# A change to a kernel

A Trainium2 kernel in Tile. Each change is traced through the code before it is run; then its result is given, and at the end why.

## The inputs

From the reference program:

~~~python
D_MODEL = 1024
BATCH = 1
SEQ = 256
DEPTH = 1
CONV_CH = 512
CONV_KERNEL = 31
ATTN_HEADS = 4
ATTN_HEAD_DIM = 64
ATTN_V_DIM = 2 * ATTN_HEAD_DIM
ATTN_WIDTH = ATTN_HEADS * ATTN_V_DIM
MIX_WIDTH = CONV_CH + ATTN_WIDTH
IN_COLS = 2 * CONV_CH + 3 * ATTN_WIDTH
N_EXPERTS = 32
TOP_K = 4
D_FF = D_MODEL
SWIGLU_LIMIT = 7.0
SWIGLU_ALPHA = 1.702
Q_BLOCK = 128
ROW_BLOCK = 256
N_MOD = 6
EPS = 1e-5
kernel_name = "hymba_conformer_diffattn_moe_adaln"
_drawn_inputs = setup_inputs
def setup_inputs(seed: int = 0) -> dict:
    key = jax.random.key(seed)
    ks = jax.random.split(key, 24)
    L, D, E = DEPTH, D_MODEL, N_EXPERTS
    n = lambda k, shape, s: jax.random.normal(k, shape, jnp.float32) * s
    return {
        "x": n(ks[0], (BATCH, SEQ, D), 1.0),
        "c": n(ks[1], (BATCH, D), 1.0),
        "w_ada": n(ks[2], (L, D, N_MOD * D), 0.5 * D ** -0.5),
        "b_ada": n(ks[3], (L, N_MOD * D), 0.02),
        "norm1_g": 1.0 + n(ks[4], (L, D), 0.02),
        "w_in": n(ks[5], (L, D, IN_COLS), D ** -0.5),
        "q_norm_g": 1.0 + n(ks[6], (L, ATTN_HEAD_DIM), 0.02),
        "k_norm_g": 1.0 + n(ks[7], (L, ATTN_HEAD_DIM), 0.02),
        "lambda_q1": n(ks[8], (L, ATTN_HEAD_DIM), 0.1),
        "lambda_k1": n(ks[9], (L, ATTN_HEAD_DIM), 0.1),
        "lambda_q2": n(ks[10], (L, ATTN_HEAD_DIM), 0.1),
        "lambda_k2": n(ks[11], (L, ATTN_HEAD_DIM), 0.1),
        "subln_g": 1.0 + n(ks[12], (L, ATTN_V_DIM), 0.02),
        "conv_w": n(ks[13], (L, CONV_KERNEL, CONV_CH), CONV_KERNEL ** -0.5),
        "conv_b": n(ks[14], (L, CONV_CH), 0.02),
        "conv_ln_g": 1.0 + n(ks[15], (L, CONV_CH), 0.02),
        "conv_ln_b": n(ks[16], (L, CONV_CH), 0.02),
        "w_out": n(ks[17], (L, MIX_WIDTH, D), MIX_WIDTH ** -0.5),
        "norm2_g": 1.0 + n(ks[18], (L, D), 0.02),
        "w_router": n(ks[19], (L, D, E), D ** -0.5),
        "b_router": n(ks[20], (L, E), 0.01),
        "w_gate_up": n(ks[21], (L, E, D, 2 * D_FF), D ** -0.5),
        "b_gate_up": n(ks[22], (L, E, 2 * D_FF), 0.02),
        "w_down": n(ks[23], (L, E, D_FF, D), D_FF ** -0.5),
        "b_down": n(jax.random.fold_in(key, 99), (L, E, D), 0.02),
    }
def setup_inputs(seed=0):
    import zlib
    import numpy as np
    out = dict(_drawn_inputs(seed))
    spreads = {}
    factors = {'norm1_g': 6.111,
     'q_norm_g': 8.0,
     'k_norm_g': 8.0,
     'lambda_q1': 3.524,
     'lambda_k1': 8.0,
     'lambda_q2': 8.0,
     'subln_g': 7.83,
     'conv_b': 8.0,
     'conv_ln_g': 8.0,
     'conv_ln_b': 8.0,
     'norm2_g': 3.878,
     'b_router': 4.593,
     'b_gate_up': 8.0,
     'b_down': 8.0}
    for name, (base, spread) in spreads.items():
        noise = np.random.default_rng([zlib.crc32(name.encode()), seed]).standard_normal(out[name].shape)
        drawn = base * np.exp(spread * noise) if base else spread * noise
        out[name] = __import__('jax').numpy.asarray(drawn.astype(out[name].dtype))
    for name, factor in factors.items():
        out[name] = (out[name] * factor).astype(out[name].dtype)
    return out
~~~

## The kernel

This version passes the check below.

~~~python
import concourse.bass as bass
import concourse.tile as tile
from concourse import mybir
F32 = mybir.dt.float32
BF = mybir.dt.bfloat16
I32 = mybir.dt.int32
AF = mybir.ActivationFunctionType
OP = mybir.AluOpType
AX = mybir.AxisListType
ET = mybir.EngineType
PSUM = bass.MemoryType.PSUM
T = 256
NT = 2
KD = 8
NE = 32
EPS = 1e-5
LAM0 = 0.2
SLOPES = [2.0 ** (-2 * (h + 1)) for h in range(4)]
PC = {}
_n = 0
for _name, _w in (("c", 8), ("n1", 8), ("n2", 8), ("bada", 48), ("cw", 124), ("cb", 4), ("lg", 4), ("lb", 4),
                  ("qg", 1), ("kg", 1), ("sg", 1), ("lam", 256), ("br", 32), ("wr", 256)):
    PC[_name] = (_n, _n + _w)
    _n += _w
NPAR = _n
def hybrid_layer(tc, xT_d, par_d, ada_d, win_d, wout_d, bgu_d, bdn_d, wgu_d, wdn_d, out_d):
    nc = tc.nc
    V, A, G, TE = nc.vector, nc.scalar, nc.gpsimd, nc.tensor
    opened = []
    def pool(**kw):
        p = tc.tile_pool(reuse_waits="tile", **kw)
        r = p.__enter__()
        opened.append((r, p))
        return r
    def close(r):
        i = [j for j, (a, _) in enumerate(opened) if a is r][0]
        opened.pop(i)[1].__exit__(None, None, None)
    cp = pool(name="keep", bufs=1, side="left")
    ringA = pool(name="ringA", bufs=8, side="left")
    ringW = pool(name="ringW", bufs=4, side="left")
    mid = pool(name="mid", bufs=1, side="left")
    early = pool(name="early", bufs=1, side="right")
    order = tc.manual_schedule(engines={ET.PE, ET.DVE, ET.Activation, ET.SP, ET.Pool})
    order.__enter__()
    par = mid.tile([128, NPAR], F32, name="par")
    nc.sync.dma_start(par, par_d)
    xT = cp.tile([128, KD, T], F32, name="xT")
    def load_x(q):
        nc.sync.dma_start(xT[:, 2 * q:2 * q + 2], xT_d[:, 2 * q:2 * q + 2])
    def pc(name, i=None, j=None):
        a, b = PC[name]
        if i is None:
            return par[:, a:b]
        return par[:, a + i:a + (i + 1 if j is None else j)]
    def chunk(src, pl=ringA):
        t = pl.tile([128, 2048], F32, name="w")
        nc.sync.dma_start(t, src)
        return t
    ADA, WI, WO = {}, {}, {}
    def load_ada(s, q):
        ADA[s, q] = chunk(ada_d[s, q])
    pad = early.tile([128, 4, T + 31], F32, name="pad")
    acc = early.tile([128, 4, T], F32, name="acc")
    mean512 = early.tile([128, 128], F32, name="mean512")
    lp = early.tile([128, 2, 64], F32, name="lp")
    qT = early.tile([128, 4, T], F32, name="qT")
    kT = early.tile([128, 4, T], F32, name="kT")
    alibi = early.tile([128, 4, NT, T], BF, name="alibi")
    bgu = early.tile([128, 512], F32, name="s8")
    vt = early.tile([128, NT, 512], F32, name="vt")
    dist = early.tile([128, NT, T], F32, name="sqq")
    def load_in(q):
        WI[0, q] = chunk(win_d[q], ringW)
    def load_w(w):
        for c in range(2):
            WI[w, c] = chunk(win_d[2 + 2 * w + c])
    load_ada(1, 0)
    load_x(0)
    load_in(0)
    load_x(1)
    load_ada(1, 1)
    load_x(2)
    load_x(3)
    load_in(1)
    load_ada(0, 0)
    load_ada(1, 2)
    load_in(2)
    load_ada(1, 3)
    load_in(3)
    for q in range(1, 4):
        load_ada(0, q)
    load_w(1)
    load_ada(4, 0)
    load_ada(4, 1)
    for i in range(4):
        nc.sync.dma_start(bgu[32 * i:32 * i + 32], bgu_d[:, 512 * i:512 * i + 512])
    load_w(2)
    load_ada(4, 2)
    load_ada(4, 3)
    for s in (3, 2):
        for q in range(4):
            load_ada(s, q)
        if s == 3:
            load_w(3)
    dgrid = mid.tile([128, 128], I32, name="dgrid")
    G.iota(dgrid, pattern=[[1, 128]], base=0, channel_multiplier=-1)
    iota = cp.tile([128, T], F32, name="iota")
    G.iota(iota, pattern=[[1, T]], base=1, channel_multiplier=0, allow_small_or_imprecise_dtypes=True)
    G.iota(dist, pattern=[[-128, NT], [1, T]], base=0, channel_multiplier=-1,
           allow_small_or_imprecise_dtypes=True)
    def rms_scale(ss, n, width, tag, between=lambda: None):
        m, r, t, u = [(cp if tag == "2" and i == 1 else mid).tile([128, width], I32 if i == 2 else F32, name=x + tag)
                      for i, x in enumerate(("rm", "rr", "rsi", "rsu"))]
        V.tensor_scalar(m, ss, 1.0 / n, EPS, op0=OP.mult, op1=OP.add)
        between()
        V.tensor_scalar(t, m.bitcast(I32), -0.5, 1597463007.0, op0=OP.mult, op1=OP.add)
        y = t.bitcast(F32)
        for i in range(3):
            V.tensor_tensor(u, y, y, OP.mult)
            between()
            V.scalar_tensor_tensor(u, u, -0.5, m, op0=OP.mult, op1=OP.mult)
            between()
            V.scalar_tensor_tensor(r if i == 2 else y, u, 1.5, y, op0=OP.add, op1=OP.mult)
            between()
        return r
    zero = mid.tile([128, 512], BF, name="zero")
    V.memset(zero, 0.0)
    identf = cp.tile([128, 128], F32, name="identf")
    V.tensor_scalar(identf, dgrid, 0.0, None, op0=OP.is_equal)
    V.memset(mean512, 1.0 / 512)
    V.memset(pad[:, :, 0:15], 0.0)
    V.memset(pad[:, :, 15 + T:], 0.0)
    fold = mid.tile([128, 32], F32, name="fold")
    V.tensor_add(fold, identf[:, 0:32], identf[:, 32:64])
    V.tensor_add(fold, fold, identf[:, 64:96])
    V.tensor_add(fold, fold, identf[:, 96:128])
    cwp = mid.tile([128, 4, 32], F32, name="cwp")
    V.memset(cwp[:, :, 31:], 0.0)
    quad = mid.tile([128, 1], F32, name="quad")
    V.memset(quad, 0.0)
    for i in range(4):
        V.memset(quad[32 * i:32 * i + 1], 1.0)
    ps_c = pool(name="ps_c", bufs=1, space=PSUM, side="right")
    ps_v = pool(name="ps_v", bufs=1, space=PSUM, side="left")
    rb = ps_c.tile([128, T], F32, name="rb")
    pcr = [ps_c.tile([128, 512], F32, name=f"cr{i}") for i in range(2)]
    for i in range(8):
        TE.matmul(pcr[i % 2], zero[:, 0:128], zero, start=True, stop=True)
    cs = mid.tile([128, KD], F32, name="cs")
    A.activation(cs, pc("c"), AF.Sigmoid)
    V.tensor_mul(cs, cs, pc("c"))
    V.tensor_copy(cwp[:, :, 0:31], pc("cw").rearrange("p (j i) -> p j i", i=31))
    crow = mid.tile([128, 1024], F32, name="crow")
    for h in range(2):
        for k in range(4):
            TE.transpose(pcr[h][:, k * 128:k * 128 + 128], cs[:, 4 * h + k:4 * h + k + 1].to_broadcast([128, 128]),
                         identf)
    for h in range(2):
        A.activation(crow[:, 512 * h:512 * h + 512], pcr[h], AF.Copy)
    modT = cp.tile([128, 6, KD], F32, name="modT")
    pcw = ps_c.tile([128, 4, 32], F32, name="ss")
    cwq = cwp.rearrange("p j (g s) -> p (j g) s", s=4)
    for b in range(4):
        for i in range(4):
            TE.matmul(pcw[32 * i:32 * i + 32, b], identf[:, 32 * b:32 * b + 32], cwq[:, :, i], start=True, stop=True)
    cwr = mid.tile([128, 4, 4, 8], F32, name="cwr")
    A.activation(cwr.rearrange("p b j g -> p b (j g)"), pcw, AF.Copy)
    fold_w = {}
    def make_folds(i):
        fold_w[i] = ringW.tile([128, 2048], F32, name="w")
        V.tensor_tensor(fold_w[i].rearrange("p (n b c) -> p n b c", b=4, c=32),
                        fold[:, None, None, :].to_broadcast([128, 16, 4, 32]),
                        cwr[:, :, 2 * i:2 * i + 2].rearrange("p b j g -> p (j g) b")[:, :, :, None]
                        .to_broadcast([128, 16, 4, 32]), OP.mult)
    def mod(s, q, halves=(0, 1)):
        for i in halves:
            w = ADA[s, q][:, i * 1024:i * 1024 + 1024]
            V.scalar_tensor_tensor(w, w, 1.0, crow, op0=OP.mult, op1=OP.mult,
                                   accum_out=modT[:, s, 2 * q + i:2 * q + i + 1])
        if 1 not in halves:
            return
        m = modT[:, s, 2 * q:2 * q + 2]
        V.tensor_add(m, m, pc("bada", 8 * s + 2 * q, 8 * s + 2 * q + 2))
    a1 = mid.tile([128, KD], F32, name="a1")
    hT = early.tile([128, KD, T], F32, name="hT")
    def scale1(q):
        ks = slice(2 * q, 2 * q + 2)
        V.scalar_tensor_tensor(a1[:, ks], modT[:, 1, ks], 1.0, pc("n1", 2 * q, 2 * q + 2), op0=OP.add, op1=OP.mult)
        k = 2 * q
        V.tensor_scalar(hT[:, k], xT[:, k], a1[:, k:k + 1], None, op0=OP.mult)
        A.activation(hT[:, k + 1], xT[:, k + 1], AF.Copy, scale=a1[:, k + 1:k + 2])
    def squares1(q):
        A.activation((qT, kT)[q // 2][:, q % 2 * 2:q % 2 * 2 + 2], xT[:, 2 * q:2 * q + 2], AF.Square)
    def sum1():
        ssr = ps_c.tile([128, T], F32, name="ss")
        for k in range(KD):
            g = k % 4 * 32
            TE.matmul(ssr[g:g + 32], mean512[:, 0:32], (qT, kT)[k // 4][:, k % 4], start=k < 4, stop=k > 3)
        ssrow = mid.tile([128, T], F32, name="ssrow")
        A.activation(ssrow, ssr, AF.Copy)
        return ssrow
    def sum2(row):
        ss1 = ps_c.tile([128, NT], F32, name="ss")
        for t in range(NT):
            TE.matmul(ss1[:, t:t + 1], row[:, t * 128:t * 128 + 128], quad, start=True, stop=True)
        return ss1
    def finish_h(q):
        ks = slice(2 * q, 2 * q + 2)
        V.tensor_mul(hT[:, ks], hT[:, ks], rbs[:, None, :].to_broadcast([128, 2, T]))
        for k in range(2 * q, 2 * q + 2):
            if k % 2 or q == 1:
                A.activation(hT[:, k], hT[:, k], AF.Identity, bias=modT[:, 0, k:k + 1])
            else:
                V.tensor_scalar(hT[:, k], hT[:, k], modT[:, 0, k:k + 1], None, op0=OP.add)
    pcv = [ps_v.tile([128, 2, T], F32, name=f"cv{j}") for j in range(4)]
    def conv_in(q, j):
        for g in range(2):
            for kk in range(2):
                k = 2 * q + kk
                o = kk * 1024 + g * 512 + j * 128
                TE.matmul(pcv[j][:, g], WI[0, q][:, o:o + 128], hT[:, k], start=k == 0 and g == 0,
                          stop=k == KD - 1, skip_group_check=True)
    JS = (2, 3, 1, 0)
    XS = {}
    def spread(j):
        XS[j] = ringW.tile([128, 2048], F32, name="w")[:, :4 * (T + 28)].rearrange("p (b t) -> p b t", b=4)
        for b in range(4):
            for i in range(4):
                G.dma_start(XS[j][32 * i:32 * i + 32, b], pad[32 * b:32 * b + 32, j, i:i + T + 28])
    xs2 = early.tile([128, 2, 4, T + 28], F32, name="xs")
    def spread_copies(b):
        for i in range(4):
            A.activation(xs2[32 * i:32 * i + 32, :, b], pad[32 * b:32 * b + 32, 0:2, i:i + T + 28], AF.Copy)
        if b == 3:
            for j in range(2):
                XS[j] = xs2[:, j]
    def conv(j):
        pcn = ps_s.tile([128, T], F32, name="pc")
        for g in range(8):
            for b in range(4):
                o = (j % 2 * 8 + g) * 128 + b * 32
                TE.matmul(pcn[32 * b:32 * b + 32], fold_w[j // 2][:, o:o + 32], XS[j][:, b, 4 * g:4 * g + T],
                          start=g == 0, stop=g == 7)
        A.activation(acc[:, j], pcn, AF.Identity, bias=pc("cb", j))
    tiny = mid.tile([128, 1], F32, name="tiny")
    def table(f):
        A.activation(tiny, identf[:, 0:1], f)
    a2 = cp.tile([128, KD], F32, name="a2")
    wr = mid.tile([128, KD, NE], F32, name="wr")
    b3 = cp.tile([96, 2048], BF, name="b3")
    identb = mid.tile([128, 128], BF, name="identb")
    before = mid.tile([128, 128], BF, name="before")
    onesb = mid.tile([128, 128], BF, name="onesb")
    ehot = cp.tile([96, NE], BF, name="ehot")
    eh = early.tile([96, 3, NE], F32, name="eh")
    lam = mid.tile([128, 2], F32, name="lam")
    gq8 = mid.tile([128, 1], F32, name="gq8")
    sg8 = mid.tile([128, 1], F32, name="sg8")
    for i in range(6):
        TE.matmul(pcr[i % 2], zero[:, 0:128], zero, start=True, stop=True)
    mod(1, 0)
    scale1(0)
    for q in range(4):
        squares1(q)
    mod(1, 1)
    scale1(1)
    for j in JS:
        conv_in(0, j)
    row = sum1()
    for j in JS[:2]:
        conv_in(1, j)
    ss1 = sum2(row)
    mod(0, 0)
    mod(1, 2)
    scale1(2)
    for j in JS[2:]:
        conv_in(1, j)
    A.activation(dist, dist, AF.Abs)
    for h in range(2):
        A.activation(alibi[:, h], dist, AF.Copy, scale=-SLOPES[h])
    r1 = rms_scale(ss1, 2, NT, "1")
    for j in JS[:2]:
        conv_in(2, j)
    mod(1, 3)
    scale1(3)
    for j in JS[2:]:
        conv_in(2, j)
    for t in range(NT):
        TE.transpose(rb[:, t * 128:t * 128 + 128], r1[:, t:t + 1].to_broadcast([128, 128]), identf)
    rbs = mid.tile([128, T], F32, name="ssrow")
    A.activation(rbs, rb, AF.Copy)
    for j in JS:
        conv_in(3, j)
    for h in range(2, 4):
        A.activation(alibi[:, h], dist, AF.Copy, scale=-SLOPES[h])
    for q in range(1, 4):
        mod(0, q)
    for q in range(3):
        finish_h(q)
    mv = [ps_c.tile([128, 512], F32, name=f"cr{n}") for n in range(2)]
    for n in range(2):
        for k in range(KD):
            g = k % 4 * 32
            o = k % 2 * 1024 + n * 512
            TE.matmul(mv[n][g:g + 32], modT[:, 0, k:k + 1].to_broadcast([128, 32]), WI[0, k // 2][:, o:o + 512],
                      start=k < 4, stop=k > 3)
    mvs = early.tile([128, 2, 512], F32, name="osb")
    for n in range(2):
        A.activation(mvs[:, n], mv[n], AF.Copy)
    finish_h(3)
    table(AF.Sigmoid)
    for j in JS:
        V.tensor_mul(pcv[j], pcv[j], rbs[:, None, :].to_broadcast([128, 2, T]))
    bias8 = mid.tile([128, 8], F32, name="bias8")
    def shifts():
        pb = ps_q.tile([128, 512], F32, name="pq", bufs=4)[:, :8]
        for n in range(2):
            for j in range(4):
                TE.matmul(pb[:, 4 * n + j:4 * n + j + 1], mvs[:, n, j * 128:j * 128 + 128], quad, start=True, stop=True)
        V.tensor_copy(bias8, pb)
    def glu(j):
        sg = early.tile([128, T], F32, name="qn", bufs=2)
        A.activation(sg, pcv[j][:, 1], AF.Sigmoid, bias=bias8[:, 4 + j:5 + j])
        V.scalar_tensor_tensor(pad[:, j, 15:15 + T], pcv[j][:, 0], bias8[:, j:j + 1], sg, op0=OP.add, op1=OP.mult)
    close(ps_c)
    ps_q = pool(name="ps_q", bufs=1, space=PSUM, side="right")
    mixT = mid.tile([128, KD, T], F32, name="mixT")
    pall = early.tile([128, 8, T], F32, name="s8")
    osb = early.tile([128, 8, 128], F32, name="osb")
    PQ, SQ = {}, {}
    def proj(w, t, ks=range(KD)):
        if (w, t) not in PQ:
            PQ[w, t] = ps_q.tile([128, 512], F32, name="pq", bufs=4)
        for k in ks:
            TE.matmul(PQ[w, t], hT[:, k, t * 128:t * 128 + 128],
                      WI[1 + w, k // 4][:, (k % 4) * 512:(k % 4) * 512 + 512], start=k == 0, stop=k == KD - 1)
    def head_squares(w, t):
        if t == 0:
            SQ[w] = mid.tile([128, NT, 8], F32, name=f"sq{w}")
        sq = early.tile([128, 512], F32, name="sqq")
        A.activation(sq, PQ[w, t], AF.Square)
        V.tensor_reduce(SQ[w][:, t], sq.rearrange("p (g i) -> p g i", i=64), axis=AX.X, op=OP.add)
    def head_norm(w):
        r = rms_scale(SQ[w].rearrange("p a b -> p (a b)"), 64, 16, f"q{w}")
        for t in range(NT):
            qn = early.tile([128, 8, 64], F32, name="qn", bufs=2)
            V.tensor_mul(qn, PQ[w, t].rearrange("p (g i) -> p g i", i=64),
                         r[:, 8 * t:8 * t + 8, None].to_broadcast([128, 8, 64]))
            PQ[w, t] = qn
    def head_turn(w, t):
        qn = PQ[w, t]
        tp = ps_s.tile([128, 4, 128], F32, name="pt", bufs=2)
        for h in range(4):
            TE.transpose(tp[:, h], qn[:, 2 * h:2 * h + 2].rearrange("p a b -> p (a b)"), identf)
        ts = slice(t * 128, t * 128 + 128)
        A.activation((qT, kT)[w][:, :, ts], tp, AF.Copy, scale=(gq8, pc("kg"))[w])
    SC, SM = {}, {}
    def scores(h, tag):
        SC[h] = sp = [(ps_q if tag == "pq" else ps_s).tile([128, NT, T], F32, name=tag, bufs=4 if tag == "pq" else 2)
                      for c in range(2)]
        for t in range(NT):
            for c in range(2):
                cs_ = slice(64 * c, 64 * c + 64)
                TE.matmul(sp[c][:, t], qT[cs_, h, t * 128:t * 128 + 128], kT[cs_, h], start=t == 0, stop=False,
                          skip_group_check=True)
        for c in range(2):
            TE.matmul(sp[c], identb, alibi[:, h], start=False, stop=True, skip_group_check=True)
    def softmax(h):
        sp = SC.pop(h)
        nm = early.tile([128, 2, NT], F32, name="nm", bufs=2)
        for c in range(2):
            V.tensor_reduce(nm[:, c], sp[c], axis=AX.X, op=OP.max, negate=True)
        p1 = early.tile([128, NT, T], F32, name="qn", bufs=2)
        sm = early.tile([128, 2, NT], F32, name="smx", bufs=2)
        for c in range(2):
            for t in range(NT):
                A.activation(p1[:, t] if c else pall[:, 2 * h + t], sp[c][:, t], AF.Exp, bias=nm[:, c, t:t + 1],
                             accum_out=sm[:, c, t:t + 1])
        SM[h] = p1, sm
    def difference(h):
        p1, sm = SM.pop(h)
        V.reciprocal(sm, sm)
        V.tensor_mul(sm[:, 1], sm[:, 1], nlam.to_broadcast([128, NT]))
        for t in range(NT):
            p0 = pall[:, 2 * h + t]
            V.tensor_scalar(p0, p0, sm[:, 0, t:t + 1], None, op0=OP.mult)
            V.scalar_tensor_tensor(p0, p1[:, t], sm[:, 1, t:t + 1], p0, op0=OP.mult, op1=OP.add)
    PO = {}
    def turn_p(h):
        pt = ps_s.tile([128, 2, NT, 128], F32, name="pc")
        for u in range(2):
            for kt in range(NT):
                TE.transpose(pt[:, u, kt], pall[:, 2 * h + u, kt * 128:kt * 128 + 128], identf)
        A.activation(pall[:, 2 * h:2 * h + 2], pt.rearrange("p a b c -> p a (b c)"), AF.Copy)
    def attend(u):
        h = u // 2
        if u % 4 == 0:
            PO[u // 4] = ps_s.tile([128, 4, 128], F32, name="po")
        po = PO[u // 4][:, u % 4]
        for kt in range(NT):
            TE.matmul(po, pall[:, u, kt * 128:kt * 128 + 128], vt[:, kt, h * 128:h * 128 + 128], start=kt == 0, stop=kt == NT - 1)
    OQ = {}
    def head_squares_out(i):
        OQ[i] = early.tile([128, 4, 128], F32, name="sqq")
        A.activation(OQ[i], PO[i], AF.Square)
    def head_out(i, **kw):
        sq = OQ[i]
        ss = mid.tile([128, 4], F32, name="sso", bufs=2)
        V.tensor_reduce(ss, sq, axis=AX.X, op=OP.add)
        ro = rms_scale(ss, 128, 4, f"o{i}", **kw)
        V.tensor_mul(osb[:, 4 * i:4 * i + 4], PO[i], ro[:, :, None].to_broadcast([128, 4, 128]))
    def head_mix(h):
        pt = ps_s.tile([128, NT, 128], F32, name="pt", bufs=2)
        for t in range(NT):
            TE.transpose(pt[:, t], osb[:, 2 * h + t], identf)
        A.activation(mixT[:, 4 + h], pt.rearrange("p a b -> p (a b)"), AF.Copy, scale=sg8)
    first, second = range(4), range(4, KD)
    proj(0, 0, range(2))
    shifts()
    for j in JS:
        glu(j)
    close(ps_v)
    ps_s = pool(name="ps_s", bufs=1, space=PSUM, side="left")
    proj(0, 0, range(2, KD))
    make_folds(1)
    spread(2)
    spread(3)
    mod(4, 0)
    head_squares(0, 0)
    spread_copies(0)
    V.tensor_scalar(identb, dgrid, 0.0, None, op0=OP.is_equal)
    V.tensor_scalar(before, dgrid, 0.0, None, op0=OP.is_gt)
    V.memset(onesb, 1.0)
    V.tensor_scalar(gq8, pc("qg"), 0.125, None, op0=OP.mult)
    V.tensor_scalar(sg8, pc("sg"), 1.0 - LAM0, None, op0=OP.mult)
    p3 = early.tile([128, 3, 512], BF, name="osb")
    A.activation(p3[:, 0], bgu, AF.Copy)
    V.tensor_sub(bgu, bgu, p3[:, 0])
    mod(4, 1)
    A.activation(p3[:, 1], bgu, AF.Copy)
    V.tensor_sub(bgu, bgu, p3[:, 1])
    proj(0, 1)
    head_squares(0, 1)
    head_norm(0)
    A.activation(p3[:, 2], bgu, AF.Copy)
    for k in range(3):
        for i in range(4):
            G.dma_start(b3[32 * k:32 * k + 32, 512 * i:512 * i + 512], p3[32 * i:32 * i + 32, k])
    spread_copies(1)
    make_folds(0)
    mod(4, 2)
    proj(1, 0)
    head_squares(1, 0)
    for t in range(NT):
        head_turn(0, t)
    spread_copies(2)
    mod(4, 3)
    V.scalar_tensor_tensor(a2, modT[:, 4], 1.0, pc("n2"), op0=OP.add, op1=OP.mult)
    V.tensor_mul(wr, pc("wr").rearrange("p (k e) -> p k e", e=NE), a2[:, :, None].to_broadcast([128, KD, NE]))
    for i in range(2):
        V.tensor_mul(lp[:, i], pc("lam", 128 * i, 128 * i + 64), pc("lam", 128 * i + 64, 128 * i + 128))
    V.tensor_reduce(lam, lp, axis=AX.X, op=OP.add)
    for i in range(3):
        V.tensor_scalar(eh[:, i], dgrid[:96, :NE], -32.0 * i, None, op0=OP.is_equal)
    V.tensor_add(eh[:, 0], eh[:, 0], eh[:, 1])
    V.tensor_add(ehot, eh[:, 0], eh[:, 2])
    proj(1, 1)
    spread_copies(3)
    head_squares(1, 1)
    head_norm(1)
    conv(2)
    conv(3)
    mod(3, 0)
    mod(3, 1)
    for t in range(NT):
        head_turn(1, t)
    PQ[2, 0] = ps_q.tile([128, 512], F32, name="pq", bufs=4)
    PQ[2, 1] = ps_q.tile([128, 512], F32, name="pq", bufs=4)
    scores(0, "pq")
    A.activation(lam, lam, AF.Exp)
    nlam = mid.tile([128, 1], F32, name="nlam")
    V.tensor_sub(nlam, lam[:, 1:2], lam[:, 0:1])
    V.tensor_scalar(nlam, nlam, -LAM0, None, op0=OP.add)
    conv(1)
    softmax(0)
    mod(3, 2)
    mod(3, 3)
    mod(2, 0)
    mod(2, 1)
    conv(0)
    load_ada(5, 0)
    load_ada(5, 1)
    for i in range(2):
        WO[i] = [chunk(wout_d[i, c], ringW) for c in range(2)]
    load_ada(5, 2)
    load_ada(5, 3)
    mu = ps_s.tile([128, T], F32, name="po")
    for j in JS:
        TE.matmul(mu, mean512, acc[:, j], start=j == JS[0], stop=j == JS[-1])
    scores(1, "pt")
    V.tensor_sub(acc, acc, mu[:, None, :].to_broadcast([128, 4, T]))
    sqc = early.tile([128, 4, T + 31], F32, name="pad")
    A.activation(sqc[:, :, :T], acc, AF.Square)
    proj(2, 0, first)
    vsr = ps_s.tile([128, T], F32, name="po")
    for j in range(4):
        TE.matmul(vsr[32 * j:32 * j + 32], mean512[:, 0:32], sqc[:, j, :T], start=True, stop=True)
    vrow = mid.tile([128, T], F32, name="ssrow")
    A.activation(vrow, vsr, AF.Copy)
    softmax(1)
    difference(0)
    mod(2, 2)
    proj(2, 0, second)
    A.activation(vt[:, 0], PQ[2, 0], AF.Copy)
    vs = ps_s.tile([128, 2], F32, name="po")
    for t in range(NT):
        TE.matmul(vs[:, t:t + 1], vrow[:, t * 128:t * 128 + 128], quad, start=True, stop=True)
    rv = rms_scale(vs, 1, NT, "c")
    difference(1)
    table(AF.Sigmoid)
    proj(2, 1, first)
    rbc = ps_s.tile([128, T], F32, name="po")
    for t in range(NT):
        TE.transpose(rbc[:, t * 128:t * 128 + 128], rv[:, t:t + 1].to_broadcast([128, 128]), identf)
    for j in range(4):
        V.tensor_mul(acc[:, j], acc[:, j], rbc)
        A.activation(sqc[:, j, :T], acc[:, j], AF.Sigmoid, scale=pc("lg", j), bias=pc("lb", j))
    turn_p(0)
    for j in range(4):
        A.activation(acc[:, j], acc[:, j], AF.Identity, scale=pc("lg", j), bias=pc("lb", j))
    mod(2, 3)
    proj(2, 1, second)
    A.activation(vt[:, 1], PQ[2, 1], AF.Copy)
    for j in range(4):
        V.tensor_mul(mixT[:, j], acc[:, j], sqc[:, j, :T])
    table(AF.Exp)
    turn_p(1)
    scores(2, "pq")
    scores(3, "pt")
    for u in range(4):
        attend(u)
    softmax(2)
    head_squares_out(0)
    softmax(3)
    difference(2)
    head_out(0)
    po4 = []
    def next_po():
        po4.append(ps_q.tile([128, 2, T], F32, name="pq", bufs=4))
    def out_proj(d, i, ks, first=False, last=False):
        for k in ks:
            o = (k % 2) * 1024 + d * 128
            TE.matmul(po4[d // 2][:, d % 2], WO[i][k // 2][:, o:o + 128], mixT[:, 4 * i + k],
                      start=first and k == 0 and d % 2 == 0, stop=last and k == 3, skip_group_check=True)
    next_po()
    for d in (0, 1):
        out_proj(d, 0, range(4), True)
    turn_p(2)
    difference(3)
    next_po()
    for d in (2, 3):
        out_proj(d, 0, range(4), True)
    mod(5, 0)
    turn_p(3)
    next_po()
    out_proj(4, 0, range(4), True)
    for u in range(4, 8):
        attend(u)
    out_proj(5, 0, range(4), True)
    head_squares_out(1)
    head_out(1)
    next_po()
    for d in (6, 7):
        out_proj(d, 0, range(4), True)
    for h in range(2):
        head_mix(h)
    mod(5, 1)
    for h in (2, 3):
        head_mix(h)
    sh2 = modT[:, 3]
    close(early)
    ringB = pool(name="ringB", bufs=7, side="right")
    late = pool(name="late", bufs=1, side="right")
    pattern = [ringA] * 8 + [ringB] * 7 + [ringW] * 4
    counter = [0]
    def wtile():
        pl = pattern[(counter[0]) % len(pattern)]
        counter[0] += 1
        return pl.tile([128, 2048], F32, name="w")
    def wchunk(src):
        t = wtile()
        nc.sync.dma_start(t, src)
        return t
    x2 = xT
    xtok = cp.tile([128, NT, 1024], F32, name="xtok")
    ss2 = ps_s.tile([128, 2], F32, name="po")
    S2 = {}
    s2all = late.tile([128, T], F32, name="s2all")
    ones1 = late.tile([128, 1], F32, name="ones1")
    G.memset(ones1, 1.0)
    def residual(d):
        V.scalar_tensor_tensor(x2[:, d], po4[d // 2][:, d % 2], modT[:, 2, d:d + 1], xT[:, d],
                               op0=OP.mult, op1=OP.add)
        if d:
            S2[d] = late.tile([128, T], F32, name="s2", bufs=2)
        A.activation(S2[d] if d else s2all, x2[:, d], AF.Square)
    def add_squares(d):
        V.tensor_add(s2all, s2all, S2[d])
    def squares(s2, first):
        for t in range(NT):
            TE.matmul(ss2[:, t:t + 1], s2[:, t * 128:t * 128 + 128], ones1, start=first and t == 0, stop=not first,
                      skip_group_check=True)
    def turn_x(t, q):
        px = ps_s.tile([128, 4, 128], F32, name="pt", bufs=2)
        for i in range(4):
            TE.transpose(px[:, i], x2[:, 4 * q + i, t * 128:t * 128 + 128], identf)
        A.activation(xtok[:, t, q * 512:q * 512 + 512], px.rearrange("p a b -> p (a b)"), AF.Copy)
    MODS = {0: 2, 3: 3}
    before_d = None
    for d in (0, 1, 2, 3, 4, 6, 5, 7):
        out_proj(d, 1, range(4), last=True)
        if before_d:
            add_squares(before_d)
        residual(d)
        if d in MODS:
            mod(5, MODS[d])
        before_d = d
    squares(s2all, True)
    rbias = mid.tile([128, NE], F32, name="rbias")
    sb = ps_s.tile([128, NE], F32, name="pc")
    for k in range(KD):
        TE.matmul(sb, sh2[:, k:k + 1].to_broadcast([128, 128]), pc("wr", 32 * k, 32 * k + 32),
                  start=k == 0, stop=k == KD - 1)
    squares(S2[7], False)
    V.tensor_add(rbias, sb, pc("br"))
    plq = ps_q.tile([128, 512], F32, name="pq", bufs=4)[:, :T]
    for i, d in enumerate((0, 1, 2, 3, 4, 6, 5, 7)):
        TE.matmul(plq[i % 4 * 32:i % 4 * 32 + 32], wr[:, d], x2[:, d], start=i < 4, stop=i > 3)
    lq = late.tile([128, T], F32, name="lq")
    A.activation(lq, plq, AF.Copy)
    turn_x(0, 0)
    pl = ps_s.tile([128, NT, NE], F32, name="pc")
    for t in range(NT):
        TE.matmul(pl[:, t], lq[:, t * 128:t * 128 + 128], fold, start=True, stop=True)
    turn_x(1, 0)
    for t in range(NT):
        turn_x(t, 1)
    r2 = rms_scale(ss2, 1024, NT, "2")
    L = cp.tile([128, NT, NE], F32, name="L")
    m8 = cp.tile([128, NT, 8], F32, name="m8")
    mk = cp.tile([128, NT, NE], F32, name="mk")
    eq = mid.tile([128, NT, NE], F32, name="eq")
    need = mid.tile([128, NT], F32, name="need")
    cum = mid.tile([128, NT, NE], F32, name="cum")
    ge = cp.tile([128, NT, NE], F32, name="ge")
    nmx = cp.tile([128, NT], F32, name="nmx")
    gs = cp.tile([128, NT], F32, name="gs")
    mkb = mid.tile([128, NT, NE], BF, name="mkb")
    for t in range(NT):
        V.scalar_tensor_tensor(L[:, t], pl[:, t], r2[:, t:t + 1], rbias, op0=OP.mult, op1=OP.add)
    for t in range(NT):
        V.max(m8[:, t], L[:, t])
    fourth = m8[:, :, 3:4].to_broadcast([128, NT, NE])
    V.tensor_tensor(eq, L, fourth, OP.is_equal)
    V.tensor_tensor(mk, L, fourth, OP.is_gt)
    V.tensor_reduce(need, mk, axis=AX.X, op=OP.add, negate=True)
    for t in range(NT):
        V.tensor_tensor_scan(cum[:, t], eq[:, t], eq[:, t], 0.0, op0=OP.add, op1=OP.max)
    V.tensor_scalar(need, need, 4.0, None, op0=OP.add)
    for t in range(NT):
        V.scalar_tensor_tensor(eq[:, t], cum[:, t], need[:, t:t + 1], eq[:, t], op0=OP.is_le, op1=OP.mult)
    V.tensor_add(mkb, mk, eq)
    pp = ps_s.tile([128, 3, NE], F32, name="pt", bufs=2)
    TE.matmul(pp[:, 0], before, mkb[:, 0], start=True, stop=True)
    TE.matmul(pp[:, 1], onesb, mkb[:, 0], start=True, stop=False)
    TE.matmul(pp[:, 1], before, mkb[:, 1], start=False, stop=True)
    TE.matmul(pp[:, 2], onesb, mkb[:, 0], start=True, stop=False)
    TE.matmul(pp[:, 2], onesb, mkb[:, 1], start=False, stop=True)
    warm = ps_s.tile([128, 512], F32, name="pt", bufs=2)
    for i in range(6):
        TE.matmul(warm, zero[:, 0:128], zero, start=True, stop=True)
    V.tensor_add(mk, mk, eq)
    pos = cp.tile([128, NT, NE], F32, name="pos")
    V.scalar_tensor_tensor(pos, pp[:, 0:2], 1.0, mk, op0=OP.add, op1=OP.mult)
    counts = cp.tile([1, NE + 2], F32, name="counts")
    V.tensor_copy(counts[:, :NE], pp[0:1, 2])
    cnt = cp.tile([1, NE + 2], I32, name="cnt")
    XG, S, O, PP = {}, {}, {}, {}
    def affine(dst, src, k):
        if k % 2:
            A.activation(dst, src, AF.Identity, scale=a2[:, k:k + 1], bias=sh2[:, k:k + 1])
        else:
            V.tensor_scalar(dst, src, a2[:, k:k + 1], sh2[:, k:k + 1], op0=OP.mult, op1=OP.add)
    def hots(es, name, weight):
        hot = wk.tile([128, NT, 2, 64], F32, name=name)
        for t in range(NT):
            for i, e in enumerate(es):
                V.tensor_scalar(hot[:, t, i], iota[:, 0:64], pos[:, t, e:e + 1], weight(t, e),
                                op0=OP.is_equal, op1=OP.mult)
        return hot.rearrange("p a b c -> p a (b c)")
    def gate_hots(es):
        return hots(es, "hotg", lambda t, e: ge[:, t, e:e + 1])
    def prep_hot(p):
        PP[p] = hots((2 * p, 2 * p + 1), "hot", lambda t, e: r2[:, t:t + 1])
        XG[p] = wk.tile([128, KD, 128], F32, name="xg", bufs=2)
    def gather(p, q, tag="misc"):
        px = ps_e.tile([128, 4, 128], F32, name=tag)
        for i in range(4):
            k = 4 * q + i
            for t in range(NT):
                TE.matmul(px[:, i], xtok[:, t, k * 128:k * 128 + 128], PP[p][:, t], start=t == 0, stop=t == NT - 1)
        return px
    def gathered(p, q, px):
        for i in range(4):
            affine(XG[p][:, 4 * q + i], px[:, i], 4 * q + i)
    def prep_s(p, hot, tag="pg"):
        px = ps_e.tile([128, NT, 128], F32, name=tag)
        for t in range(NT):
            TE.transpose(px[:, t], hot[:, t], identf)
        S[p] = wk.tile([128, NT, 128], F32, name="s", bufs=2)
        A.activation(S[p], px, AF.Copy)
    def scatter(p, ds):
        for d in ds:
            TE.matmul(Y[d // 2][:, d % 2], O[p][:, d * 128:d * 128 + 128], S[p].rearrange("p a b -> p (a b)"),
                      start=False, stop=False, skip_group_check=True)
    def bias(e, g, tag=None):
        P = ps_e.tile([128, 512], F32, name=tag or ("pg", "pu")[g])
        for n in range(2):
            o = g * 1024 + n * 512
            TE.matmul(P[64 * n:64 * n + 64], ehot[:, e:e + 1].to_broadcast([96, 64]), b3[:, o:o + 512],
                      start=True, stop=False)
        return P
    def gate_up(P, xg, W, between=None):
        for k in range(KD):
            if between:
                between(k)
            for n in range(2):
                o = (k % 2) * 1024 + n * 512
                TE.matmul(P[64 * n:64 * n + 64], xg[:, k], W[k // 2][:, o:o + 512], start=False, stop=k == KD - 1)
        return P
    def act_g(P, sg=None):
        gp = wk.tile([128, 512], F32, name="gp")
        V.tensor_scalar(gp, P, 7.0, None, op0=OP.min)
        if sg is None:
            sg = wk.tile([128, 512], F32, name="sg")
        A.activation(sg, gp, AF.Sigmoid, scale=1.702)
        V.tensor_mul(sg, gp, sg)
        return sg
    def act_u(P, sg, out=None):
        y = wk.tile([128, 512], F32, name="gp")
        V.tensor_scalar(y, P, -7.0, 7.0, op0=OP.max, op1=OP.min)
        out = y if out is None else out
        V.scalar_tensor_tensor(out, y, 1.0, sg, op0=OP.add, op1=OP.mult)
        return out
    def turn(y, yT=None):
        px = ps_e.tile([128, 4, 128], F32, name="pu")
        for j in range(4):
            TE.transpose(px[:, j], y[:, j * 128:j * 128 + 128], identf)
        if yT is None:
            yT = wk.tile([128, 4, 128], F32, name="yT")
        A.activation(yT[:, 0:2], px[:, 0:2], AF.Copy)
        V.tensor_copy(yT[:, 2:4], px[:, 2:4])
        return yT
    def down_part(W, f, n):
        if W is LAST:
            return W[2 * n + f // 4][:, (f % 4) * 512:(f % 4) * 512 + 512]
        o = (f % 2) * 1024 + n * 512
        return W[f // 2][:, o:o + 512]
    def down(yT, W):
        P = ps_e.tile([128, 512], F32, name="pd")
        for f in range(8):
            for n in range(2):
                half, j = divmod(f, 4)
                TE.matmul(P[64 * n:64 * n + 64], yT[:, j, half * 64:half * 64 + 64], down_part(W, f, n),
                          start=f == 0, stop=f == 7)
        return P
    def extra_hot(e, b):
        hot = wk.tile([128, NT, 64], F32, name="hx")
        for t in range(NT):
            V.tensor_scalar(hot[:, t], iota[:, 64 * b:64 * b + 64], pos[:, t, e:e + 1], r2[:, t:t + 1],
                            op0=OP.is_equal, op1=OP.mult)
        return hot
    def extra_gate(e, b, W, hot):
        xg = more2.rearrange("p (k s) -> p k s", k=KD)
        for q, tag in enumerate(("misc", "pd")):
            px = ps_e.tile([128, 4, 64], F32, name=tag)
            for i in range(4):
                k = 4 * q + i
                for t in range(NT):
                    TE.matmul(px[:, i], xtok[:, t, k * 128:k * 128 + 128], hot[:, t], start=t == 0, stop=t == NT - 1)
            for i in range(4):
                affine(xg[:, 4 * q + i], px[:, i], 4 * q + i)
        hg = more1.rearrange("p (t c s) -> p t c s", t=NT, c=2)
        for t in range(NT):
            V.tensor_scalar(hg[:, t], iota[:, None, 64 * b:64 * b + 64].to_broadcast([128, 2, 64]),
                            pos[:, t, e:e + 1], ge[:, t, e:e + 1], op0=OP.is_equal, op1=OP.mult)
        act_g(gate_up(bias(e, 0), xg, W), more3)
        px = ps_e.tile([128, NT, 128], F32, name="misc")
        for t in range(NT):
            TE.transpose(px[:, t], more1[:, t * 128:t * 128 + 128], identf)
        A.activation(more1.rearrange("p (a b) -> p a b", a=NT), px, AF.Copy)
    def extra_up(e, W):
        xg = more2.rearrange("p (k s) -> p k s", k=KD)
        act_u(gate_up(bias(e, 1, "misc"), xg, W), more3, more3)
    def extra_down(W):
        P = down(turn(more3, more2.rearrange("p (a b) -> p a b", a=4)), W)
        V.tensor_copy(more2[0:64], P[0:64])
        A.activation(more2[64:128], P[64:128], AF.Copy)
        for d in range(KD):
            hs = slice(d // 4 * 64, d // 4 * 64 + 64)
            TE.matmul(Y[d // 2][:, d % 2], more2[hs, (d % 4) * 128:(d % 4) * 128 + 128], more1[hs],
                      start=False, stop=False, skip_group_check=True)
    def extra(e, b, W, D):
        extra_gate(e, b, W[0:4], extra_hot(e, b))
        extra_up(e, W[4:8])
        extra_down(D)
    def count(i, engines=(ET.PE, ET.Activation, ET.DVE)):
        return nc.values_load(cnt[0:1, i:i + 1], engines=engines, min_val=0, max_val=2 * T,
                              skip_runtime_bounds_check_because="a count of tokens")
    LAST = []
    def expert_weights(e, again=False):
        gu = [wchunk(wgu_d[e, c // 4, c % 4]) for c in range(8)]
        if e < NE - 1 or again:
            return gu, [wchunk(wdn_d[e, c]) for c in range(4)]
        for n in range(2):
            for g in range(2):
                t = wtile()
                for c in range(2):
                    nc.sync.dma_start(t.rearrange("p (f d) -> p f d", d=512)[:, 2 * c:2 * c + 2],
                                      wdn_d[e, 2 * g + c].rearrange("p (f d) -> p f d", d=1024)[:, :, 512 * n:512 * n + 512])
                LAST.append(t)
        return gu, LAST
    close(late)
    close(ps_s)
    close(ps_q)
    close(mid)
    wk = pool(name="work", bufs=1, side="left")
    ps_y = pool(name="ps_y", bufs=1, space=PSUM, side="left")
    ps_e = pool(name="ps_e", bufs=1, space=PSUM, side="right")
    more1 = wk.tile([128, 256], F32, name="more1")
    more2 = wk.tile([128, 512], F32, name="more2")
    more3 = wk.tile([128, 512], F32, name="more3")
    Y = [ps_y.tile([128, 2, T], F32, name=f"y{i}") for i in range(4)]
    prep_hot(0)
    first = [gather(0, 0), gather(0, 1, "pd")]
    for q in range(2):
        gathered(0, q, first[q])
    PG = bias(0, 0)
    V.tensor_reduce(counts[:, NE:NE + 1], counts[:, :NE], axis=AX.X, op=OP.max)
    V.tensor_scalar(counts[:, NE + 1:], counts[:, NE - 1:NE], 64.0, counts[:, NE:NE + 1], op0=OP.add, op1=OP.max)
    V.tensor_copy(cnt, counts)
    V.tensor_scalar(nmx, m8[:, :, 0], -1.0, None, op0=OP.mult)
    for t in range(NT):
        A.activation(ge[:, t], L[:, t], AF.Exp, bias=nmx[:, t:t + 1])
    V.tensor_mul(ge, ge, mk)
    V.tensor_reduce(gs, ge, axis=AX.X, op=OP.add)
    V.reciprocal(gs, gs)
    V.tensor_mul(ge, ge, gs[:, :, None].to_broadcast([128, NT, NE]))
    bdn = wk.tile([NE, 1024], F32, name="o", bufs=2)
    nc.gpsimd.dma_start(bdn, bdn_d)
    gT = wk.tile([NE, T], F32, name="s", bufs=2)
    def turn_gates(k):
        if k == 6:
            pgt = ps_e.tile([128, T], F32, name="pu")
            for t in range(NT):
                TE.transpose(pgt[0:32, t * 128:t * 128 + 128], ge[:, t], identf)
            V.tensor_copy(gT, pgt[0:32])
    def turned_out(k):
        if k > 1:
            scatter(NE // 2 - 1, (k - 2,))
    for e in range(NE):
        p, i = divmod(e, 2)
        W, D = expert_weights(e)
        xg = XG[p][:, :, 64 * i:64 * i + 64]
        hx = extra_hot(e, 1)
        last = e == NE - 1
        sg = act_g(gate_up(PG, xg, W[0:4], turn_gates if e == 0 else turned_out if last else None))
        n = count(e)
        with tc.If(n > 64):
            extra_gate(e, 1, W[0:4], hx)
        if i == 0 and p + 1 < NE // 2:
            prep_hot(p + 1)
        if e == NE - 2:
            hotg = gate_hots((e, e + 1))
            hotd = hots((e + 1, e + 1), "hot", lambda t, e: ge[:, t, e:e + 1])
        elif i == 1 and not last:
            hotg = gate_hots((e - 1, e))
        y = act_u(gate_up(bias(e, 1), xg, W[4:8]), sg)
        if last:
            prep_s(p + 1, hotd, "misc")
            scatter(p, (6, 7))
        if e == NE - 2 or i == 1 and not last:
            prep_s(p, hotg)
        if p + 1 < NE // 2:
            px = gather(p + 1, i)
        yT = turn(y)
        if p + 1 < NE // 2:
            gathered(p + 1, i, px)
        with tc.If(n > 64):
            extra_up(e, W[4:8])
        if e == NE - 2:
            scatter(p - 1, range(KD))
        elif p and not last:
            scatter(p - 1, range(4 * i, 4 * i + 4))
        if e == 0:
            for d in range(KD):
                TE.matmul(Y[d // 2][:, d % 2], bdn[:, d * 128:d * 128 + 128], gT, start=d % 2 == 0, stop=False,
                          skip_group_check=True)
        if last:
            break
        PG = bias(e + 1, 0)
        P = down(yT, D)
        if i == 0:
            O[p] = wk.tile([128, 1024], F32, name="o", bufs=2)
            if e == NE - 2:
                G.memset(O[p][64:128], 0.0)
        for h in range(2):
            dst = O[p][64 * i:64 * i + 64, 512 * h:512 * h + 512]
            if h == 0:
                V.tensor_copy(dst, P[0:64])
            else:
                A.activation(dst, P[64:128], AF.Copy)
        with tc.If(n > 64):
            extra_down(D)
    def add_out(d):
        V.scalar_tensor_tensor(x2[:, d], Y[d // 2][:, d % 2], modT[:, 5, d:d + 1], x2[:, d],
                               op0=OP.mult, op1=OP.add)
        if d % 2:
            nc.sync.dma_start(out_d[:, d - 1:d + 1], x2[:, d - 1:d + 1])
    ends = []
    for h in range(2):
        P = ps_e.tile([128, 512], F32, name=("pd", "pg")[h])
        for f in range(8):
            half, j = divmod(f, 4)
            o = f % 2 * 64
            TE.matmul(P[o:o + 64], yT[:, j, half * 64:half * 64 + 64], down_part(D, f, h), start=f < 2, stop=f > 5)
        o = wk.tile([128, 512], F32, name=("gp", "sg")[h])
        V.tensor_copy(o[:, 0:256], P[:, 0:256])
        A.activation(o[:, 256:512], P[:, 256:512], AF.Copy)
        ends.append(o)
    for d in range(KD):
        j = d % 4
        TE.matmul(Y[d // 2][:, d % 2], ends[d // 4][:, j * 128:j * 128 + 128], S[p + 1].rearrange("p a b -> p (a b)"),
                  start=False, stop=d % 2 == 1, skip_group_check=True)
        if d % 2:
            add_out(d - 1)
            add_out(d)
    every = (ET.PE, ET.Activation, ET.DVE, ET.SP)
    nil = wk.tile([128, 256], F32, name="hot").bitcast(BF)
    V.memset(nil, 0.0)
    late_n = count(NE + 1, every)
    with tc.If(late_n > 128):
        for j in range(4):
            TE.matmul(Y[j].rearrange("p a b -> p (a b)"), nil[:, 0:128], nil, start=True, stop=False,
                      skip_group_check=True)
    with tc.If(n > 64):
        extra_down(D)
    most_n = count(NE, every)
    with tc.If(most_n > 128):
        for e in range(NE):
            n = count(e, every)
            with tc.If(n > 128):
                W, D = expert_weights(e, True)
                extra(e, 2, W, D)
                with tc.If(n > 192):
                    extra(e, 3, W, D)
    with tc.If(late_n > 128):
        for d in range(KD):
            add_out(d)
    order.__exit__(None, None, None)
    for r, p in reversed(opened):
        p.__exit__(None, None, None)
def kernel(**inputs):
    import numpy as np
    import concourse.bacc as bacc
    from concourse.bass_utils import run_bass_kernel_spmd
    a = {k: np.asarray(v) for k, v in inputs.items()}
    def cols(v):
        return v.reshape(-1, 128).T
    def rows(v):
        return np.broadcast_to(v.reshape(1, -1), (128, v.size))
    par = np.concatenate([
        cols(a["c"][0]), cols(a["norm1_g"][0]), cols(a["norm2_g"][0]), cols(a["b_ada"][0]),
        a["conv_w"][0].reshape(31, 4, 128).transpose(2, 1, 0).reshape(128, 124),
        cols(a["conv_b"][0]), cols(a["conv_ln_g"][0]), cols(a["conv_ln_b"][0]),
        np.concatenate([a["q_norm_g"][0]] * 2)[:, None], np.concatenate([a["k_norm_g"][0]] * 2)[:, None],
        a["subln_g"][0][:, None],
        rows(np.concatenate([a[f"lambda_{n}"][0] for n in ("q1", "k1", "q2", "k2")])),
        rows(a["b_router"][0]),
        a["w_router"][0].reshape(8, 128, 32).transpose(1, 0, 2).reshape(128, 256)], axis=1)
    w_in = a["w_in"][0]
    win = np.empty((10, 128, 2048), np.float32)
    win[:4] = w_in[:, :1024].reshape(4, 2, 128, 1024).transpose(0, 2, 1, 3).reshape(4, 128, 2048)
    win[4:] = w_in[:, 1024:].reshape(2, 4, 128, 3, 512).transpose(3, 0, 2, 1, 4).reshape(6, 128, 2048)
    arrays = {
        "xT": a["x"][0].reshape(256, 8, 128).transpose(2, 1, 0),
        "par": par,
        "ada": a["w_ada"][0].T.reshape(6, 4, 2, 128, 1024).transpose(0, 1, 3, 2, 4).reshape(6, 4, 128, 2048),
        "win": win,
        "wout": a["w_out"][0].reshape(2, 2, 2, 128, 1024).transpose(0, 1, 3, 2, 4).reshape(2, 2, 128, 2048),
        "bgu": a["b_gate_up"][0],
        "bdn": a["b_down"][0],
        "wgu": a["w_gate_up"][0].reshape(32, 4, 2, 128, 2, 1024).transpose(0, 4, 1, 3, 2, 5)
                                .reshape(32, 2, 4, 128, 2048),
        "wdn": a["w_down"][0].reshape(32, 4, 2, 128, 1024).transpose(0, 1, 3, 2, 4).reshape(32, 4, 128, 2048),
    }
    arrays = {f"in_{k}_dram": np.ascontiguousarray(v) for k, v in arrays.items()}
    nc = bacc.Bacc("TRN2", target_bir_lowering=False, num_devices=1)
    args = [nc.dram_tensor(k, v.shape, mybir.dt.from_np(v.dtype), kind="ExternalInput").ap()
            for k, v in arrays.items()]
    args.append(nc.dram_tensor("out_0_dram", (128, 8, 256), F32, kind="ExternalOutput").ap())
    with tile.TileContext(nc) as tc:
        hybrid_layer(tc, *args)
    r = run_bass_kernel_spmd(nc, [arrays], core_ids=[0])
    got = np.asarray(r.results[0]["out_0_dram"])
    return np.ascontiguousarray(got.transpose(2, 1, 0)).reshape(1, 256, 1024)
~~~

## The check

Each version is built for the chip and then run in the instruction-level simulator with its race detector on. The run must end, and the outputs must be finite and agree with the reference within bounds. A version can fail by a data race, a semaphore race, a deadlock, NaN or inf, wrong values, a read of memory that it has not written, or a refusal by the build. The simulator fills memory that was never written with NaN and refuses most reads of bytes that still belong to an earlier tile. Tile gives a tile its slot at its first write; tiles of one tag take their slots in the order in which the code first writes them, while other ready work may be reordered; a deadlock over slots is found when the kernel is built.

## Change 1, to the kernel above

~~~diff
--- before.py
+++ after.py
@@ -866,15 +866,19 @@
                 TE.transpose(pgt[0:32, t * 128:t * 128 + 128], ge[:, t], identf)
             V.tensor_copy(gT, pgt[0:32])
     def turned_out(k):
-        if k > 1:
-            scatter(NE // 2 - 1, (k - 2,))
+        if k in (3, 6):
+            scatter(NE // 2 - 1, range(k - 3, k))
+    def turned_before(k):
+        if k in (3, 6):
+            scatter(NE // 2 - 2, range(4 * (k // 6), 4 * (k // 6) + 4))
     for e in range(NE):
         p, i = divmod(e, 2)
         W, D = expert_weights(e)
         xg = XG[p][:, :, 64 * i:64 * i + 64]
         hx = extra_hot(e, 1)
         last = e == NE - 1
-        sg = act_g(gate_up(PG, xg, W[0:4], turn_gates if e == 0 else turned_out if last else None))
+        sg = act_g(gate_up(PG, xg, W[0:4], turn_gates if e == 0 else turned_out if last else
+                           turned_before if e == NE - 2 else None))
         n = count(e)
         with tc.If(n > 64):
             extra_gate(e, 1, W[0:4], hx)
@@ -898,9 +902,7 @@
             gathered(p + 1, i, px)
         with tc.If(n > 64):
             extra_up(e, W[4:8])
-        if e == NE - 2:
-            scatter(p - 1, range(KD))
-        elif p and not last:
+        if p and e < NE - 2:
             scatter(p - 1, range(4 * i, 4 * i + 4))
         if e == 0:
             for d in range(KD):
@@ -927,6 +929,8 @@
                                op0=OP.mult, op1=OP.add)
         if d % 2:
             nc.sync.dma_start(out_d[:, d - 1:d + 1], x2[:, d - 1:d + 1])
+    every = (ET.PE, ET.Activation, ET.DVE, ET.SP)
+    late_n = count(NE + 1, every)
     ends = []
     for h in range(2):
         P = ps_e.tile([128, 512], F32, name=("pd", "pg")[h])
@@ -945,26 +949,23 @@
         if d % 2:
             add_out(d - 1)
             add_out(d)
-    every = (ET.PE, ET.Activation, ET.DVE, ET.SP)
-    nil = wk.tile([128, 256], F32, name="hot").bitcast(BF)
-    V.memset(nil, 0.0)
-    late_n = count(NE + 1, every)
     with tc.If(late_n > 128):
+        nil = wk.tile([128, 256], F32, name="hot").bitcast(BF)
+        V.memset(nil, 0.0)
         for j in range(4):
             TE.matmul(Y[j].rearrange("p a b -> p (a b)"), nil[:, 0:128], nil, start=True, stop=False,
                       skip_group_check=True)
-    with tc.If(n > 64):
-        extra_down(D)
-    most_n = count(NE, every)
-    with tc.If(most_n > 128):
-        for e in range(NE):
-            n = count(e, every)
-            with tc.If(n > 128):
-                W, D = expert_weights(e, True)
-                extra(e, 2, W, D)
-                with tc.If(n > 192):
-                    extra(e, 3, W, D)
-    with tc.If(late_n > 128):
+        with tc.If(n > 64):
+            extra_down(D)
+        most_n = count(NE, every)
+        with tc.If(most_n > 128):
+            for e in range(NE):
+                n = count(e, every)
+                with tc.If(n > 128):
+                    W, D = expert_weights(e, True)
+                    extra(e, 2, W, D)
+                    with tc.If(n > 192):
+                        extra(e, 3, W, D)
         for d in range(KD):
             add_out(d)
     order.__exit__(None, None, None)
~~~

### Trace

1. The hunks in order.
- Hunk 1: `turned_out` scatters pair 15 as d 0..2 at k=3 and d 3..5 at k=6. The new `turned_before` scatters pair 14 at k=3 and k=6. Touched: `Y` banks, `O` (tag `o`, bufs 2), `S` (tag `s`, bufs 2).
- Hunk 1, end: `turned_before` becomes the `between` hook of `gate_up` for e=30.
- Hunk 2: the later `scatter(p - 1, range(KD))` at e=30 goes, and the ordinary scatter is limited to `p and e < NE - 2`.
- Hunk 3: `every` and `late_n = count(NE + 1, every)` move ahead of the `ends` loop. They read `cnt[0:1, 33:34]` into registers on PE, ACT, DVE and SP.
- Hunk 4: `nil` (tag `hot`), its memset, the last `extra_down(D)`, `most_n`, the overflow loop and the second `add_out` pass all go inside one `tc.If(late_n > 128)`.

2. Coverage of pair 15. The old hook ran k=2..7 with `(k - 2,)`, giving d 0..5. The new one gives `range(0, 3)` at k=3 and `range(3, 6)` at k=6, the same six. `scatter(p, (6, 7))` under `if last:` is unchanged, so each d is added once. `O[15]` was written at e=30: rows 0:64 by the two copies, rows 64:128 by `G.memset(O[p][64:128], 0.0)`. `S[15]` was written by `prep_s(p, hotg)` at e=30. Both precede the e=31 `gate_up` in code, as before.

3. Coverage of pair 14. At k=3, `3 // 6 = 0` gives `range(0, 4)`. At k=6, `6 // 6 = 1` gives `range(4, 8)`. All eight d appear once, and `NE // 2 - 2 = 14` equals the old `p - 1` for p=15.

4. The ordinary scatter by hand. At e=0 and e=1, p=0 and nothing is scattered. At e=2 it is pair 0, d 0..3, and at e=3 pair 0, d 4..7. At e=16 it is pair 7, d 0..3. At e=29, 29 < 30 holds and it is pair 13, d 4..7. At e=30 and e=31 the condition is false, which matches the old branch apart from the moved scatter. Pairs 0..15 are each added exactly once.

5. Are `O[14]` and `S[14]` complete when the moved reads are traced? `O[14]` is allocated at e=28 (`if i == 0`), rows 0:64 are written then, and rows 64:128 at the end of e=29. `S[14]` comes from `prep_s(p, hotg)` under `i == 1 and not last` at e=29. The hook fires in e=30, after both writes in code, so the dictionary entries exist. The PE matmul reads SBUF tiles written by DVE and ACT through tracked tiles, so Tile draws those read-after-write edges.

6. Can the earlier position make PE wait on something behind it? The scatter at e=30, k=3 needs the copies from `P` (tag `pd`), which need `down(yT, D)` of e=29. That is earlier on the PE queue. Those copies sit on DVE and ACT ahead of e=30's `extra_hot` and `act_g`, so they depend on nothing that follows the hook. The wait may stall PE briefly but forms no cycle.

7. Slots of `s` and `o`. With two slots, the order is `gT`, S0, ..., S14, S15, S16. S15 (e=30) takes the slot of S13, last read at e=29. S16 (`prep_s(p + 1, hotd, "misc")`, e=31) takes the slot of S14, whose last read now comes earlier than before. For `o`, O15 at the end of e=30 takes the slot of O13, also free since e=29. The move only shortens the lives of O14 and S14.

8. Accumulation bits with the scatter inside an open group. `PG` lives in bank `pg` of `ps_e`, and `Y[0..3]` are four `[128, 2, 256]` fp32 tiles of 2 KiB in `ps_y`, one bank each. The scatter uses `start=False`. The Trainium skill page "PSUM — Partial Sum Buffer" states that a first-flagged matmul clears written-bits, and only in its own bank, while an unflagged one adds where the bit is set. The bits of `Y` were set at e=0 by the `bdn` matmuls, and `pg` is untouched by the scatter. The other writers of `Y` nearby, such as `extra_down` of e=29, are also on PE. The Trainium skill page "TensorE: Matmul & The Clock Gate" states that matmuls start and end in program order. The fp32 summation order does not change.

9. Does nesting drop work that used to run? `counts[:, NE + 1:]` is `max(counts[31] + 64, counts[NE])`, and `counts[NE]` is the maximum count. If n (expert 31) exceeds 64, then `late_n` exceeds 128. If `most_n` exceeds 128, `late_n` does too. Both inner conditions therefore imply the outer one, and the nested form runs the same instructions in the same order: clear `Y`, `extra_down`, overflow experts, `add_out`.

10. Which `n` does the nested `tc.If(n > 64)` see? It is traced before the inner `for e` rebinds `n`, so it is the value from `count(31)`, held on PE, ACT and DVE. Its body `extra_down` uses only `TE`, `V` and `A`. The outer block contains SP work (`expert_weights` loads, the `add_out` stores), and `late_n` is loaded on SP through `every`. No Pool instruction falls inside, since the `G.memset` belongs to e=30 of the main loop.

11. The moved `late_n` load. `cnt` is written once by `V.tensor_copy(cnt, counts)` before the expert loop and never again, so the value is the same at the earlier point. On SP the load now stands between the last weight DMAs and the `out_d` stores, and it waits only on that old write. Its register stays live across the `ends` loop beside `n`, one extra value over a straight stretch of code. It previously lived until the second `tc.If(late_n > 128)` in any case.

12. `nil` inside the block. Tag `hot` has one slot, last held by `hotd` from e=30, whose readers are the transposes of `prep_s(p + 1, hotd, "misc")` at e=31. Those finish outside and before the block, so the memset can take the slot. Writer and readers of `nil` are now under one condition: if it is false, nothing writes or reads it; if true, `V.memset(nil, 0.0)` covers all 512 bf16 columns before the four matmuls read `nil[:, 0:128]` and `nil`. No later tile uses `hot`, since `extra_hot` uses `hx`. Tiles wholly allocated inside an `If` already occur in `extra_gate` (`gp`, `misc`, `pd`), and this one's whole life likewise ends within the block.

13. Hazards at the block edge. The clearing matmuls overwrite `Y` after the DVE reads in the first `add_out`. The second `add_out` rewrites `x2` after the first stores read it, and stores `out_d` again. These accesses crossed an `If` boundary before and still do, with the first-pass accesses outside and earlier, on tracked tiles. The separate blocks that merge carried no ordering beyond program order of the same dependent accesses, which is kept inside the single block. Nesting depth grows from three to four, with `most_n` loaded inside a conditional as `count(e, every)` already was. The Trainium skill does not say whether a depth limit exists, and the printed lines show none.

14. Weighing. Each pair is scattered once, slots are freed no later than before, and the merged condition is implied by both inner ones. The riskiest new access is the pair-14 scatter reading `O[14]` inside e=30's `gate_up`; it is closed by the copies into `O[p][64 * i:64 * i + 64, ...]` at the end of e=29, which precede it in code and depend only on earlier PE work. The remaining risk is a build refusal over the deeper nesting or `nil` in the block, which the code does not show. The version is expected to pass.

Verdict before the run: it passes the check (chance of passing: 84 in 100).

### Result

The version deadlocked.

~~~text
DeadlockException: Deadlock detected!
Tile w_9290 (needed by I-9282, BassTileConditionalBlock from kernel.py::961) is waiting for a slot of tag 'w' (without tag= or offset=, a tile's tag is its name) of pool 'ringA' (bufs=8); only 4 of that tag's slots are held (by w_9021, w_9024, w_9027, w_9030), but this control-flow block can't start until as many are free as its body uses.
If the tiles on a line above must be live at the same time, raise bufs= for their tag or give some of them another tag.
  line 1013, in kernel: with tile.TileContext(nc) as tc:
~~~

## Trying a fix

Counting from the last hunk's start, new line 949, line 961 is `with tc.If(most_n > 128):`. Its body draws `w` tiles for the overflow experts and needs all eight `ringA` slots; four are held. Expert 31 starts at tile 31 * 12 = 372, and 372 mod 19 = 11: its eight gate/up tiles take positions 11 to 18, its four `LAST` tiles positions 0 to 3, all `ringA`. So the holders are likely `LAST`, last read by `extra_down(D)`. Hunk 4 put that read and line 961 into one `tc.If(late_n > 128)`, so the slots are likely returned only after the block that itself waits for them. The repair is to end that block between `extra_down(D)` and `most_n`. Splitting costs no slots.

~~~diff
--- before.py
+++ after.py
@@ -958,4 +958,5 @@
         with tc.If(n > 64):
             extra_down(D)
+    with tc.If(late_n > 128):
         most_n = count(NE, every)
         with tc.If(most_n > 128):
~~~

The first block now clears `Y` and runs the last `extra_down(D)`, drawing no `w` tile. Once it ends, `LAST` has no reader left, so all eight `ringA` slots can be free before the second block. Both test the unchanged `late_n`, so clearing, overflow experts and `add_out` keep their order. No tile is added. The remaining risk is the deeper nesting, or `nil` living inside a block, which the deadlock may have hidden; a pass is more likely. Chance of passing: 86 in 100.

The patched version passed the check.

The run confirms that ending the block after `extra_down(D)` removes the deadlock; the patched version was not run on a chip. It cures the fault and gives up one part of the change, the single block: `late_n > 128` is tested twice. It passed with `nil` inside the block and four levels of `tc.If`.

## Why change 1 failed

By the message, the control-flow block at line 961 can't start until as many of the `ringA` slots are free as its body uses. Before the change, the last expert's down projection sat in a top-level block that ended before the overflow block began, so its weights and the overflow weights never had to fit together. Change 1 put both inside one `with tc.If(late_n > 128):`. The inner `with tc.If(n > 64):` still ends before line 961, but a tile made outside the outer block and read in it keeps its slot until the outer block ends. The four `LAST` tiles and the eight slots of the overflow body then had to fit in the 8 of `ringA` together. The objection comes from slot allocation.

On a chip. The build stops while the instructions are being ordered, so no program exists and nothing reaches a chip.

The trace in hindsight. Step 13 went wrong: "The separate blocks that merge carried no ordering beyond program order of the same dependent accesses". The end of a top-level block was also the point where outside tiles read in it gave back their slots; once the blocks were nested in one, the end of the inner block no longer did that. Step 10 noted the "`expert_weights` loads" in the outer block, but checked only engines. Step 7 counted slots for `s` and `o`, and step 12 for `hot`; no step counted tag `w`, although `pattern`, `counter` and `wtile` are printed.

Step 9 is right that both inner conditions imply the outer one, but that says nothing of when slots are freed. Step 14 repeats the error in "slots are freed no later than before". It put the remaining risk on the deeper nesting and `nil`; the patched version keeps both and passes.

To carry over. When a change merges `tc.If` blocks or moves work into one, count for each tag of each pool the slots held by outside tiles that the body reads, plus the slots that the body itself uses, and compare the sum with `bufs`. The end of the outermost block can be the place where the slots of outside tiles are released.
